# A change to a kernel

A Trainium2 kernel in Tile for eight cores. Each change is traced through the code before it is run; then its result is given, and at the end why.

## The inputs

From the reference program:

~~~python
D_MODEL = 1024
BATCH = 1
SEQ = 256
DEPTH = 2
MIX_WIDTH = D_MODEL
DA_WIDTH = MIX_WIDTH // 2
SC_WIDTH = MIX_WIDTH // 4
LRU_WIDTH = MIX_WIDTH - DA_WIDTH - SC_WIDTH
DA_HEAD_DIM = 64
DA_HEADS = DA_WIDTH // (2 * DA_HEAD_DIM)
Q_BLOCK = 128
NUM_BUCKETS = 32
MAX_DISTANCE = 128
SUBLN_EPS = 1e-5
SC_KERNEL = 3
LRU_BLOCKS = 4
LRU_BLOCK = LRU_WIDTH // LRU_BLOCKS
LRU_CONV = 4
LRU_C = 8.0
D_FF = 2816
RMS_EPS = 1e-6
NEG_INF = -1e30
IN_SPLIT_WIDTHS = (DA_WIDTH, DA_WIDTH, DA_WIDTH,
                   SC_WIDTH, SC_WIDTH, SC_WIDTH,
                   LRU_WIDTH, LRU_WIDTH)
IN_WIDTH = sum(IN_SPLIT_WIDTHS)
IN_SPLIT_POINTS = tuple(int(v) for v in np.cumsum(IN_SPLIT_WIDTHS)[:-1])
kernel_name = "hymba_diffattn_shortconv_rglru_macaron"
~~~

The reference program's inputs, by name, type and shape, before any split over the cores:

~~~text
x: bfloat16 [1, 256, 1024]
rel_bias: bfloat16 [32, 8]
ffn1_norm: bfloat16 [2, 1024]
ffn1_gate: bfloat16 [2, 1024, 2816]
ffn1_up: bfloat16 [2, 1024, 2816]
ffn1_down: bfloat16 [2, 2816, 1024]
mix_norm: bfloat16 [2, 1024]
w_in: bfloat16 [2, 1024, 2816]
w_out: bfloat16 [2, 1024, 1024]
lam_q1: bfloat16 [2, 64]
lam_k1: bfloat16 [2, 64]
lam_q2: bfloat16 [2, 64]
lam_k2: bfloat16 [2, 64]
subln_gain: bfloat16 [2, 128]
sc_conv_w: bfloat16 [2, 3, 256]
lru_conv_w: bfloat16 [2, 4, 256]
lru_conv_b: bfloat16 [2, 256]
lru_wa: bfloat16 [2, 4, 64, 64]
lru_ba: bfloat16 [2, 4, 64]
lru_wx: bfloat16 [2, 4, 64, 64]
lru_bx: bfloat16 [2, 4, 64]
lru_lambda: bfloat16 [2, 256]
ffn2_norm: bfloat16 [2, 1024]
ffn2_gate: bfloat16 [2, 1024, 2816]
ffn2_up: bfloat16 [2, 1024, 2816]
ffn2_down: bfloat16 [2, 2816, 1024]
final_norm: bfloat16 [1024]
~~~

## The kernel

This version passes the check below. Lines that stand in the diff are not repeated here, as marked.

~~~python
import math
import ml_dtypes
import numpy as np
import concourse.bass as bass
from concourse import mybir
D, S, DFF, NL = 1024, 256, 2816, 2
NC = 8
F = DFF // NC
FT = [(0, 128), (128, 128), (256, 96)]
KT = 8
C8 = ("core_a", "core_b", "hbm")
C4 = ("core_a", "core_b")
A = mybir.AluOpType
AF = mybir.ActivationFunctionType
BF = mybir.dt.bfloat16
F32 = mybir.dt.float32
I32 = mybir.dt.int32
AX = mybir.AxisListType
WM = 576
def input_shard_spec():
    s = {}
    for n in ("ffn1", "ffn2"):
        s[n + "_gate"] = (None, None, C8)
        s[n + "_up"] = (None, None, C8)
        s[n + "_down"] = (None, C8, None)
    s["w_out"] = (None, None, C8)
    s["rel_bias"] = (None, C4)
    s["lru_wa"] = (None, C4, None, "hbm")
    s["lru_wx"] = (None, C4, None, "hbm")
    s["lru_ba"] = (None, C4, "hbm")
    s["lru_bx"] = (None, C4, "hbm")
    s["lru_lambda"] = (None, C8)
    s["lru_conv_w"] = (None, None, C4)
    s["lru_conv_b"] = (None, C4)
    s["sc_conv_w"] = (None, None, C8)
    s["subln_gain"] = (None, "hbm")
    return s
def _bucket_onehot():
    n = np.maximum(np.arange(384) * -1 + 382 - 127, 0)
    nf = np.maximum(n, 1).astype(np.float32)
    large = 16 + (np.log(nf / np.float32(16)) / np.float32(math.log(8)) * np.float32(16)).astype(np.int32)
    large = np.minimum(large, 31)
    b = np.where(n < 16, n, large)
    u = 382 - np.arange(384)
    oh = np.zeros((33, 384), np.float32)
    for w in range(384):
        oh[32 if u[w] < 127 else b[w], w] = 1.0
    return oh.astype(ml_dtypes.bfloat16)
def kernel(tc, ins, outs):
    nc = tc.nc
    out = outs[0]
    V, SC, PE, GP, SP = nc.vector, nc.scalar, nc.tensor, nc.gpsimd, nc.sync
    eye = np.eye(128, dtype=np.float32)
    consts_np = np.concatenate([eye, eye[::-1], np.ones((128, 128), np.float32)], axis=1).astype(ml_dtypes.bfloat16)
    consts_d = nc.inline_tensor(consts_np, name="k_consts")
    oh_d = nc.inline_tensor(_bucket_onehot(), name="k_onehot")
    eyef_d = nc.inline_tensor(eye, name="k_eyef")
    tbl_d = nc.dram_tensor("k_bias_tbl", [2, 384], BF)
    pools = []
    def pool(name, **kw):
        p = (tc.psum_pool if kw.pop("psum", False) else tc.sbuf_pool)(name=name, **kw)
        pools.append(p)
        return p.__enter__()
    P = pool("persist", bufs=1)
    X = pool("xch", bufs=1)
    W = pool("wffn", bufs=3)
    T = pool("tmp", bufs=2)
    PG = pool("ps_gu", bufs=4, psum=True)
    PD = pool("ps_dn", bufs=2, psum=True)
    PM = pool("ps_ms", bufs=2, psum=True)
    def pt(shape, dt, name):
        return P.tile(shape, dt, name=name)
    spid = SP.partition_id()
# ... lines 74 to 79 stand in the diff
    LAST = ORDER[-1]
    a2a, agx, agy, ags = {}, {}, {}, {}
    for f, l in ORDER:
        for h in range(2):
            key = (f, l, h)
            if f == "mix":
                agy[key] = X.tile([128, NC, 128], BF, name=f"agy_{l}{h}")
            else:
                a2a[key] = X.tile([128, NC, 128], BF, name=f"a2a_{f}{l}{h}")
            agx[key] = X.tile([128, NC, 128], BF, name=f"agx_{f}{l}{h}")
            ags[key] = X.tile([128, NC, 1], F32, name=f"ags_{f}{l}{h}")
    allb = list(a2a.values()) + list(agx.values()) + list(agy.values()) + list(ags.values())
    ccm = tc.collective(replica_groups=[list(range(8))], shared_outs=[b[:] for b in allb], sems=len(allb))
    cc = ccm.__enter__()
    msm = tc.manual_schedule()
    msm.__enter__()
    semi = iter(cc.sems)
    def bcast(dst, src, **pat):
        s = next(semi)
        inc = cc.remote_dma_broadcast_einops(dst[:], src, remote_sem=s, **pat)
        cc.wait_inc(s, inc, acquire=[dst[:]])
    def gather(dst, src):
        bcast(dst, src, repeat="R p f -> S p R f")
    def alltoall(dst, src):
        bcast(dst, src, rearrange="R p S f -> S p R f")
    xr_ = ins["x"][0]
    xin = [pt([128, D], BF, f"xin{h}") for h in range(2)]
    consts = pt([128, 384], BF, "consts")
    ident, antid, ones = consts[:, 0:128], consts[:, 128:256], consts[:, 256:384]
# ... lines 109 to 146 stand in the diff
    relb = pt([33, 2], BF, "relb")
# ... lines 148 to 167 stand in the diff
    SP.dma_start(out=wax[:, :, 32:64], in_=ins["lru_wx"].rearrange("l o i j -> i (l o) j"))
    SP.dma_start(out=prow[0:8, :], in_=ins["lru_conv_w"].rearrange("l k c -> (l k) c"))
    SP.dma_start(out=prow[8:10, :], in_=ins["lru_conv_b"][:, :])
    SP.dma_start(out=prow[10:12, :], in_=ins["subln_gain"][:, :])
    SP.dma_start(out=prow[12:18, 0:32], in_=ins["sc_conv_w"].rearrange("l k c -> (l k) c"))
    SP.dma_start(out=prow[18:20, 0:32], in_=ins["lru_lambda"][:, :])
    SP.dma_start(out=prow[20:22, 0:32], in_=ins["lru_ba"].rearrange("l o c -> (l o) c"))
    SP.dma_start(out=prow[20:22, 32:64], in_=ins["lru_bx"].rearrange("l o c -> (l o) c"))
# ... lines 176 to 191 stand in the diff
    gown = {k: pt([128, 1], F32, f"gown_{k[0]}{k[1]}") for k in ORDER[1:]}
    xsg = {}
    def rms(s1, tag):
        r = T.tile([128, 1], F32, name="r", tag="r" + tag)
        GP.tensor_tensor(out=r[:], in0=s1[:], in1=neghalf[:], op=A.pow)
        return r
    def sum_stat(buf, c, tag):
        tot = T.tile([128, 1], F32, name="tot", tag="tot" + tag)
        V.tensor_reduce(out=tot[:], in_=buf[:].rearrange("p r o -> p (r o)"), axis=AX.X, op=A.add)
        s1 = T.tile([128, 1], F32, name="s1", tag="s1" + tag)
        V.tensor_scalar(out=s1[:], in0=tot[:], scalar1=c / D, scalar2=c * 1e-6, op0=A.mult, op1=A.add)
        return s1
# ... lines 204 to 218 stand in the diff
        i = ORDER.index(nxt)
        if i + 1 < len(ORDER):
            n2 = ORDER[i + 1]
            nx = T.tile([128, 128], F32, name="xsg", tag=f"xsg{h}")
            GP.tensor_scalar(out=nx[:], in0=xs, scalar1=gown[n2][:, 0:1], scalar2=None, op0=A.mult)
            xsg[h] = nx
    def ffn(f, l, h, x, s1f, state):
        key = (f, l, h)
        w, wd = wgu[f, l], wdn[f, l]
        last = (f, l) == LAST
        yield 0.0
        G = PG.tile([128, F], F32, name="G", tag="gu")
# ... lines 231 to 247 stand in the diff
            rT = PM.tile([128, 128], F32, name="rT", tag="ms")
# ... lines 249 to 275 stand in the diff
                PE.matmul(rd[:], ident, b[:, r, :], start=(r == 0), stop=(r == NC - 1))
# ... lines 277 to 283 stand in the diff
        V.tensor_tensor(out=xf[:], in0=rd[:], in1=rTs[:], op=A.add)
        xo = T.tile([128, 128], BF, name="xo", tag="xo")
        V.tensor_tensor(out=xo[:], in0=xf[:], in1=fnb[:], op=A.mult)
        gather(agx[key], xo[:])
        sqf = T.tile([128, 128], F32, name="sqf", tag="sqf")
        so = T.tile([128, 1], F32, name="so", tag="so")
        SC.activation(out=sqf[:], in_=xf[:], func=AF.Square, accum_out=so[:])
        gather(ags[key], so[:])
        yield 9.3
        s1 = sum_stat(ags[key], 1.0, "n")
        rf = rms(s1, "n")
        yield 9.6
        res = T.tile([128, D], BF, name="res", tag="res")
        bf_ = agx[key][:].rearrange("p r c -> p (r c)")
# ... lines 298 to 303 stand in the diff
    x0, s10 = [], []
    for h in range(2):
        sqx = T.tile([128, D], BF, name="sqx", tag="sqx")
        ss = T.tile([128, 1], F32, name="ss0", tag="ss0")
        SC.activation(out=sqx[:], in_=xin[h][:], func=AF.Square, accum_out=ss[:])
        s1 = pt([128, 1], F32, f"s10_{h}")
        V.tensor_scalar(out=s1[:], in0=ss[:], scalar1=4.0 / D, scalar2=4e-6, op0=A.mult, op1=A.add)
        s10.append(s1)
        xg = pt([128, KT, 128], BF, f"xg{h}")
        for j in range(2):
            tp = PG.tile([128, 4, 128], BF, name="tp", tag="gu")
            for k in range(4):
                PE.transpose(tp[:, k, :], xin[h][:, 128 * (4 * j + k):128 * (4 * j + k) + 128], ident)
            V.tensor_tensor(out=xg[:, 4 * j:4 * j + 4, :], in0=tp[:], in1=gcol[:, 4 * j:4 * j + 4].unsqueeze(2).to_broadcast([128, 4, 128]), op=A.mult)
        x0.append(xg)
    def prep0():
        yield 3.0
        gp2 = PM.tile([128, 48], BF, name="gp2", tag="ms")
        PE.transpose(gp2[:], gn[:], ident[0:48, 0:48])
        V.tensor_copy(out=gcol[:, 16:48], in_=gp2[:, 16:48])
        for k in ORDER[1:]:
            V.tensor_copy(out=gown[k][:], in_=gcol[:, bass.ds(vpid + GC[k], 1)])
        for h in range(2):
            op_ = PM.tile([128, 128], BF, name="op_", tag="ms")
            PE.transpose(op_[:], xown[:, h, :], ident)
            V.tensor_copy(out=xres[:, 128 * h:128 * h + 128], in_=op_[:])
            nx = T.tile([128, 128], F32, name="xsg", tag=f"xsg{h}")
            V.tensor_scalar(out=nx[:], in0=op_[:], scalar1=gown[ORDER[1]][:, 0:1], scalar2=None, op0=A.mult)
            xsg[h] = nx
    pc = pt([64, 40], F32, "pc")
    pcb = pt([64, 2], BF, "pcb")
    sp4 = pt([32, NL], F32, "sp4")
    nsp4 = pt([32, NL], F32, "nsp4")
    nl = pt([128, NL], F32, "nl")
    sg = pt([64, NL], F32, "sg")
    wg4, bgh, scd = [], [], []
    def prep1():
        yield 5.0
        pps = PM.tile([64, 40], BF, name="pps", tag="ms")
        PE.transpose(pps[:], prow[:], ident[0:40, 0:40])
        V.tensor_copy(out=pc[:], in_=pps[:])
        V.tensor_copy(out=pcb[:], in_=pps[:, 8:10])
        tps = PM.tile([2, 384], F32, name="tps", tag="ms")
# ... lines 347 to 355 stand in the diff
        u1 = pt([32, NL], F32, "u1")
        cr = pt([32, NL], F32, "cr")
        rec = pt([32, NL], F32, "rec")
        lnu = pt([32, NL], F32, "lnu")
        lmb = pc[0:32, 18:20]
        V.tensor_scalar(out=ab[:], in0=lmb, scalar1=-1.0, scalar2=None, op0=A.mult)
        V.tensor_tensor(out=ab[:], in0=ab[:], in1=lmb, op=A.max)
        SC.activation(out=ex[:], in_=ab[:], func=AF.Exp, scale=-1.0)
        V.tensor_scalar(out=u1[:], in0=ex[:], scalar1=1.0, scalar2=None, op0=A.add)
        V.tensor_scalar(out=cr[:], in0=u1[:], scalar1=-1.0, scalar2=None, op0=A.add)
        V.tensor_tensor(out=cr[:], in0=ex[:], in1=cr[:], op=A.subtract)
        V.reciprocal(out=rec[:], in_=u1[:])
        V.tensor_tensor(out=cr[:], in0=cr[:], in1=rec[:], op=A.mult)
        lp = pt([128, 2, NL, 64], F32, "lp")
        V.tensor_tensor(out=lp[:, 0], in0=lamt[:, 0], in1=lamt[:, 1], op=A.mult)
        V.tensor_tensor(out=lp[:, 1], in0=lamt[:, 2], in1=lamt[:, 3], op=A.mult)
        ls = pt([128, 2, NL], F32, "ls")
        V.tensor_reduce(out=ls[:], in_=lp[:], axis=AX.X, op=A.add)
        SC.activation(out=ls[:], in_=ls[:], func=AF.Exp)
        SC.activation(out=lnu[:], in_=u1[:], func=AF.Ln)
        V.tensor_tensor(out=nl[:], in0=ls[:, 1, :], in1=ls[:, 0, :], op=A.subtract)
        for l in range(NL):
            li = 0.8 - 0.6 * math.exp(-0.3 * l)
            V.tensor_scalar(out=nl[:, l:l + 1], in0=nl[:, l:l + 1], scalar1=-li, scalar2=None, op0=A.add)
            V.tensor_scalar(out=sg[:, l:l + 1], in0=pc[:, 10 + l:11 + l], scalar1=1.0 - li, scalar2=None, op0=A.mult)
        V.tensor_tensor(out=lnu[:], in0=lnu[:], in1=cr[:], op=A.add)
        V.tensor_scalar(out=ab[:], in0=lmb, scalar1=-1.0, scalar2=0.0, op0=A.mult, op1=A.max)
        V.tensor_tensor(out=lnu[:], in0=lnu[:], in1=ab[:], op=A.add)
        V.tensor_scalar(out=sp4[:], in0=lnu[:], scalar1=4.0, scalar2=None, op0=A.mult)
        V.tensor_scalar(out=nsp4[:], in0=lnu[:], scalar1=-4.0, scalar2=None, op0=A.mult)
        yield 6.0
        for l in range(NL):
            yield 6.0 + l
            w = pt([64, 4, 96], BF, f"wg4_{l}")
            wraw = pt([64, 96], BF, f"wraw_{l}")
            GP.tensor_copy(out=wraw[:, 0:64], in_=wax[:, l, :])
            V.tensor_copy(out=wraw[:, 64:96], in_=consts[0:64, bass.ds(vhf * 32, 32)])
            for k in range(4):
                V.tensor_scalar(out=w[:, k, :], in0=wraw[:], scalar1=pc[:, 4 * l + k:4 * l + k + 1], scalar2=None, op0=A.mult)
            wg4.append(w)
            bp = PM.tile([96, 1], F32, name="bp", tag="ms")
            PE.matmul(bp[:], wraw[:], pcb[:, l:l + 1], start=True, stop=True)
            b1 = pt([96, 1], F32, f"b1_{l}")
            V.tensor_scalar(out=b1[0:64], in0=bp[0:64], scalar1=pc[0:64, 20 + l:21 + l], scalar2=0.5, op0=A.add, op1=A.mult)
            V.tensor_copy(out=b1[64:96], in_=bp[64:96])
            bgh.append(b1)
            s = pt([32, 3, 32], BF, f"scd_{l}")
            for k in range(3):
                V.tensor_scalar(out=s[:, k, :], in0=consts[0:32, 0:32], scalar1=pc[0:32, 12 + 3 * l + k:13 + 3 * l + k], scalar2=None, op0=A.mult)
            scd.append(s)
    mst = []
    def mix_state(l):
        st = dict(za=[], v=[], lxs=pt([64, 3 + S], BF, f"lxs{l}"), hs=pt([32, S], F32, f"hs{l}"), cx=pt([32, 2 + S], BF, f"cx{l}"))
        GP.memset(st["lxs"][:, 0:3], 0.0)
        GP.memset(st["cx"][:, 0:2], 0.0)
        mst.append(st)
    def mixer(l, h, x, s1f, state):
        key = ("mix", l, h)
        w = wmx[l]
        o0 = 128 * h
        yield 0.0
        if h == 0:
            mix_state(l)
            V.tensor_scalar(out=w[:, :, 0:128], in0=w[:, :, 0:128], scalar1=0.125, scalar2=None, op0=A.mult)
        st = mst[l]
# ... lines 421 to 448 stand in the diff
        for m in range(2):
            PE.matmul(LL[m][:], antid, bm[:, m, 256 - nk:256], start=True, stop=False)
        for bk in range(nb):
# ... lines 452 to 566 stand in the diff
        for i, (f, l) in enumerate(ORDER):
            off = OFF[i] if h else 0.0
            gen = mixer(l, h, x, s1f, None) if f == "mix" else ffn(f, l, h, x, s1f, None)
            for dt in gen:
                yield t + off + dt
            t += DUR[f]
            key = (f, l, h)
            x = agx[key]
            if i + 1 < len(ORDER):
# ... lines 576 to 586 stand in the diff
        t = next(g, None)
        if t is not None:
            heap.append((t, i))
    while heap:
        heap.sort()
        t, i = heap.pop(0)
        t = next(gens[i], None)
        if t is not None:
            heap.append((t, i))
    msm.__exit__(None, None, None)
    ccm.__exit__(None, None, None)
    for p in reversed(pools):
        p.__exit__(None, None, None)
~~~

## The check

Each version is built for the chip and then run in the instruction-level simulator with its race detector on. The run must end, and the outputs must be finite and agree with the reference within bounds. A version can fail by a data race, a semaphore race, a deadlock, NaN or inf, wrong values, a read of memory that it has not written, or a refusal by the build. The simulator fills memory that was never written with NaN and refuses most reads of bytes that still belong to an earlier tile. Tile gives a tile its slot at its first write; tiles of one tag take their slots in the order in which the code first writes them, while other ready work may be reordered; a deadlock over slots is found when the kernel is built.

## Change 1, to the kernel above

~~~diff
--- before.py
+++ after.py
@@ -74,6 +74,8 @@
     sh = SP.snap(spid // 2)
     vpid = V.partition_id()
     vhf = V.snap(vpid % 2)
+    apid = SC.partition_id()
+    ahf = SC.snap(apid % 2)
     ORDER = []
     for l in range(NL):
         ORDER += [("ffn1", l), ("mix", l), ("ffn2", l)]
@@ -109,38 +111,62 @@
     gn = pt([48, 128], BF, "gn")
     GN = ("ffn1_norm", "mix_norm", "ffn2_norm")
     wgu, wdn, wmx, wo = {}, {}, {}, {}
-    def load_gu(f, l, split=False):
-        t = W.tile([128, KT, 2 * F], BF, name=f"wgu_{f}{l}", tag="wgu")
+    from concourse.mybir import DependencyClass, DependencyInfo, DependencyReason
+    loads = []
+    def queue(cost, fn):
+        loads.append((cost, fn))
+    def issue(budget, after=None):
+        first = True
+        while loads and budget > 0:
+            cost, fn = loads.pop(0)
+            ins_ = fn()
+            if first and after is not None:
+                tc.add_manual_dep(ins_.ins, after.ins.name, DependencyInfo(DependencyClass.Sync, DependencyReason.SCHED_ONLY), reason="load pacing")
+            first = False
+            budget -= cost
+    def qload(cost, out, in_):
+        queue(cost, lambda: SP.dma_start(out=out, in_=in_))
+    def load_gu(f, l):
+        def first():
+            t = W.tile([128, KT, 2 * F], BF, name=f"wgu_{f}{l}", tag="wgu")
+            wgu[f, l] = t
+            return t
         g = ins[f + "_gate"][l].rearrange("(k p) c -> p k c", p=128)
         u = ins[f + "_up"][l].rearrange("(k p) c -> p k c", p=128)
         for base, src in ((0, g), (F, u)):
             for k in range(0, KT, 2):
-                SP.dma_start(out=t[:, k:k + 2, base:base + F], in_=src[:, k:k + 2, :])
-        wgu[f, l] = t
+                def go(base=base, src=src, k=k):
+                    t = wgu[f, l] if (f, l) in wgu else first()
+                    return SP.dma_start(out=t[:, k:k + 2, base:base + F], in_=src[:, k:k + 2, :])
+                queue(0.54, go)
     def load_dn(f, l):
-        t = W.tile([128, 3, D], BF, name=f"wdn_{f}{l}", tag="wdn")
         d = ins[f + "_down"][l]
         for i, (o, n) in enumerate(FT):
-            SP.dma_start(out=t[0:n, i, :], in_=d[o:o + n, :])
-        wdn[f, l] = t
+            def go(i=i, o=o, n=n):
+                if (f, l) not in wdn:
+                    wdn[f, l] = W.tile([128, 3, D], BF, name=f"wdn_{f}{l}", tag="wdn")
+                return SP.dma_start(out=wdn[f, l][0:n, i, :], in_=d[o:o + n, :])
+            queue(0.75, go)
     def load_mx(l):
         t = pt([128, KT, WM], BF, f"wmx_{l}")
         w = ins["w_in"][l].rearrange("(k p) c -> p k c", p=128)
-        sl = lambda o, src, n: SP.dma_start(out=t[:, :, o:o + n], in_=w[:, :, src])
+        sl = lambda o, src, n, c: qload(c, t[:, :, o:o + n], w[:, :, src])
+        for o, base in ((0, 0), (128, 512)):
+            for j in range(2):
+                qload(0.73, t[:, 4 * j:4 * j + 4, o:o + 128], w[:, 4 * j:4 * j + 4, bass.ds(base + sh * 128, 128)])
+        sl(512, bass.ds(2304 + sh * 64, 64), 64, 0.73)
+        for j in range(3):
+            sl(256 + 32 * j, bass.ds(1536 + 256 * j + spid * 32, 32), 32, 0.45)
+        sl(256 + 96, bass.ds(2560 + spid * 32, 32), 32, 0.45)
         for j in range(2):
-            for o, base in ((0, 0), (128, 512), (384, 1024)):
-                SP.dma_start(out=t[:, 4 * j:4 * j + 4, o:o + 128], in_=w[:, 4 * j:4 * j + 4, bass.ds(base + sh * 128, 128)])
-        sl(512, bass.ds(2304 + sh * 64, 64), 64)
-        for j in range(3):
-            sl(256 + 32 * j, bass.ds(1536 + 256 * j + spid * 32, 32), 32)
-        sl(256 + 96, bass.ds(2560 + spid * 32, 32), 32)
+            qload(0.73, t[:, 4 * j:4 * j + 4, 384:512], w[:, 4 * j:4 * j + 4, bass.ds(1024 + sh * 128, 128)])
         wmx[l] = t
     def load_wo(l):
         t = pt([128, NC, 128], BF, f"wo_{l}")
         w = ins["w_out"][l]
-        SP.dma_start(out=t[0:64, :, :], in_=w[0:512, :].rearrange("(r p) c -> p r c", p=64))
-        SP.dma_start(out=t[64:96, :, :], in_=w[512:768, :].rearrange("(r p) c -> p r c", p=32))
-        SP.dma_start(out=t[96:128, :, :], in_=w[768:1024, :].rearrange("(r p) c -> p r c", p=32))
+        qload(0.73, t[0:64, :, :], w[0:512, :].rearrange("(r p) c -> p r c", p=64))
+        qload(0.36, t[64:96, :, :], w[512:768, :].rearrange("(r p) c -> p r c", p=32))
+        qload(0.36, t[96:128, :, :], w[768:1024, :].rearrange("(r p) c -> p r c", p=32))
         wo[l] = t
     neghalf = pt([128, 1], F32, "neghalf")
     V.memset(neghalf[:], -0.5)
@@ -148,20 +174,24 @@
     V.memset(relb[:], -1.0e30)
     prow = pt([40, 64], BF, "prow")
     V.memset(prow[:], 0.0)
+    warm = pt([128, 512], BF, "warm")
+    V.memset(warm[:], 1.0)
     SP.dma_start(out=xin[0][:], in_=xr_[0:128, :])
     SC.dma_start(out=consts[:], in_=consts_d[:, :])
     SC.dma_start(out=gn[0:16, :], in_=ins[GN[0]].rearrange("l (k p) -> (l k) p", p=128))
+    SP.dma_start(out=xin[1][:], in_=xr_[128:256, :])
     load_gu("ffn1", 0)
-    SP.dma_start(out=xin[1][:], in_=xr_[128:256, :])
+    load_dn("ffn1", 0)
+    issue(100)
     for i in (1, 2):
         SC.dma_start(out=gn[16 * i:16 * i + 16, :], in_=ins[GN[i]].rearrange("l (k p) -> (l k) p", p=128))
-    load_dn("ffn1", 0)
     xown = pt([128, 2, 128], BF, "xown")
     SP.dma_start(out=xown[:], in_=xr_.rearrange("(h p) d -> p h d", p=128)[:, :, bass.ds(spid * 128, 128)])
-    load_mx(0)
     oh = pt([33, 384], BF, "oh")
     wax = pt([64, NL, 64], BF, "wax")
     lamt = pt([128, 4, NL, 64], BF, "lamt")
+    load_mx(0)
+    issue(2.9)
     SP.dma_start(out=relb[0:32, :], in_=ins["rel_bias"][:, :])
     SP.dma_start(out=oh[:], in_=oh_d[:, :])
     SP.dma_start(out=wax[:, :, 0:32], in_=ins["lru_wa"].rearrange("l o i j -> i (l o) j"))
@@ -176,16 +206,17 @@
     for i, n in enumerate(("lam_q1", "lam_k1", "lam_q2", "lam_k2")):
         SP.dma_start(out=lamt[:, i, :, :], in_=ins[n].rearrange("(o l) d -> o l d", o=1).to_broadcast([128, NL, 64]))
     bm = pt([128, 2, 256], BF, "bm")
-    def load_rest():
-        load_wo(0)
-        load_gu("ffn2", 0)
-        load_dn("ffn2", 0)
-        load_gu("ffn1", 1)
-        load_dn("ffn1", 1)
-        load_mx(1)
-        load_wo(1)
+    issue(100)
+    load_wo(0)
+    load_gu("ffn2", 0)
+    load_dn("ffn2", 0)
+    load_gu("ffn1", 1)
+    load_dn("ffn1", 1)
+    load_mx(1)
+    load_wo(1)
     eyef = pt([128, 128], F32, "eyef")
     fnb = pt([128, 128], BF, "fnb")
+    BUDGET = 1.8
     gcol = pt([128, 48], F32, "gcol")
     GC = {("ffn1", 0): 0, ("ffn1", 1): 8, ("mix", 0): 16, ("mix", 1): 24, ("ffn2", 0): 32, ("ffn2", 1): 40}
     xres = pt([128, S], F32, "xres")
@@ -204,15 +235,16 @@
     def update(rd, h, key, nxt, g0):
         xs = xres[:, 128 * h:128 * h + 128]
         xo = T.tile([128, 128], BF, name="xo", tag="xo")
-        V.scalar_tensor_tensor(out=xo[:], in0=rd[:], scalar=gown[nxt][:, 0:1], in1=xsg[h][:], op0=A.mult, op1=A.add)
+        xi = V.scalar_tensor_tensor(out=xo[:], in0=rd[:], scalar=gown[nxt][:, 0:1], in1=xsg[h][:], op0=A.mult, op1=A.add)
         gather(agx[key], xo[:])
+        issue(BUDGET, xi)
         V.tensor_tensor(out=xs, in0=rd[:], in1=xs, op=A.add)
-        yield g0 + 0.3
+        yield g0 + 0.4
         sq = T.tile([128, 128], BF, name="sq", tag="sq")
         SC.activation(out=sq[:], in_=xs, func=AF.Square)
         st = PM.tile([128, 1], F32, name="st", tag="ms")
         PE.matmul(st[:], sq[:], ones[:, 0:1], start=True, stop=True)
-        yield g0 + 0.6
+        yield g0 + 0.65
         so = T.tile([128, 1], F32, name="so", tag="so")
         SC.copy(out=so[:], in_=st[:])
         gather(ags[key], so[:])
@@ -231,17 +263,17 @@
         U = PG.tile([128, F], F32, name="U", tag="gu")
         for k in range(KT):
             PE.matmul(G[:], x[:, k, :], w[:, k, 0:F], start=(k == 0), stop=(k == KT - 1))
-        yield 0.8
+        yield 0.7
         s1 = s1f()
         rh = rms(s1, "n")
         r2 = T.tile([128, 1], F32, name="r2", tag="r2")
         V.reciprocal(out=r2[:], in_=s1[:])
-        yield 1.3
+        yield 1.45
         for k in range(KT):
             PE.matmul(U[:], x[:, k, :], w[:, k, F:2 * F], start=(k == 0), stop=(k == KT - 1))
         th = T.tile([128, F], F32, name="th", tag="th")
         SC.activation(out=th[:], in_=G[:], func=AF.Tanh, scale=rh[:, 0:1])
-        yield 1.9
+        yield 2.2
         mm_ = T.tile([128, F], F32, name="mm_", tag="mm_")
         V.scalar_tensor_tensor(out=mm_[:], in0=th[:], scalar=1.0, in1=G[:], op0=A.add, op1=A.mult)
         if last:
@@ -249,27 +281,32 @@
             PE.transpose(rT[:], xres[:, 128 * h:128 * h + 128], eyef[:])
             rTs = pt([128, 128], F32, f"rTs{h}")
             SC.copy(out=rTs[:], in_=rT[:])
-        yield 2.5
+        yield 2.9
         hh = T.tile([128, F], BF, name="hh", tag="hh")
         hT = T.tile([128, 3, 128], BF, name="hT", tag="hT")
-        for i, (o, n) in enumerate(FT):
-            V.scalar_tensor_tensor(out=hh[:, o:o + n], in0=mm_[:, o:o + n], scalar=r2[:, 0:1], in1=U[:, o:o + n], op0=A.mult, op1=A.mult)
-        for i, (o, n) in enumerate(FT):
-            tp = PM.tile([128, 128], BF, name="hTp", tag="ms")
-            PE.transpose(tp[0:n, :], hh[:, o:o + n], ident)
-            SC.copy(out=hT[0:n, i, :], in_=tp[0:n, :])
+        tp = PM.tile([128, 3, 128], BF, name="hTp", tag="ms")
+        for a_, b_ in ((0, 128), (128, F)):
+            V.scalar_tensor_tensor(out=hh[:, a_:b_], in0=mm_[:, a_:b_], scalar=r2[:, 0:1], in1=U[:, a_:b_], op0=A.mult, op1=A.mult)
         yield 3.2
+        PE.transpose(tp[:, 0, :], hh[:, 0:128], ident)
+        SC.copy(out=hT[:, 0, :], in_=tp[:, 0, :])
+        PE.transpose(tp[:, 1, :], hh[:, 128:256], ident)
+        PE.transpose(tp[0:96, 2, :], hh[:, 256:F], ident)
+        SC.copy(out=hT[:, 1, :], in_=tp[:, 1, :])
+        SC.copy(out=hT[0:96, 2, :], in_=tp[0:96, 2, :])
+        yield 3.8
         Dp = [PD.tile([128, 512], F32, name="Dp", tag="dn") for _ in range(2)]
         for i, (o, n) in enumerate(FT):
             for j in range(2):
                 PE.matmul(Dp[j][:], hT[0:n, i, :], wd[0:n, i, 512 * j:512 * j + 512], start=(i == 0), stop=(i == 2))
-        yield 4.4
+        yield 5.2
         pay = T.tile([128, NC, 128], BF, name="pay", tag="pay")
         SC.copy(out=pay[:, 0:4, :], in_=Dp[0][:].rearrange("p (r c) -> p r c", r=4))
-        V.tensor_copy(out=pay[:, 4:8, :], in_=Dp[1][:].rearrange("p (r c) -> p r c", r=4))
+        pi = V.tensor_copy(out=pay[:, 4:8, :], in_=Dp[1][:].rearrange("p (r c) -> p r c", r=4))
         b = a2a[key]
         alltoall(b, pay[:])
-        yield 7.0
+        issue(BUDGET, pi)
+        yield 7.5
         rd = PM.tile([128, 128], F32, name="rd", tag="ms")
         for r in range(NC):
             if last:
@@ -277,7 +314,7 @@
             else:
                 PE.matmul(rd[:], b[:, r, :], ident, start=(r == 0), stop=(r == NC - 1))
         if not last:
-            yield from update(rd, h, key, ORDER[ORDER.index((f, l)) + 1], 7.5)
+            yield from update(rd, h, key, ORDER[ORDER.index((f, l)) + 1], 8.1)
             return
         yield 7.5
         xf = T.tile([128, 128], F32, name="xf", tag="xf")
@@ -298,6 +335,9 @@
         V.tensor_scalar(out=res[:, 0:640], in0=bf_[:, 0:640], scalar1=rf[:, 0:1], scalar2=None, op0=A.mult)
         SC.activation(out=res[:, 640:D], in_=bf_[:, 640:D], func=AF.Copy, scale=rf[:, 0:1])
         SP.dma_start(out=out[0, 128 * h:128 * h + 128, :], in_=res[:])
+    for i in range(8):
+        wp = PD.tile([128, 512], F32, name="wp", tag="dn")
+        PE.matmul(wp[:], warm[:, 0:128], warm[:], start=True, stop=True)
     gps = PM.tile([128, 48], BF, name="gps", tag="ms")
     PE.transpose(gps[:, 0:16], gn[0:16, :], ident[0:16, 0:16])
     V.tensor_copy(out=gcol[:, 0:16], in_=gps[:, 0:16])
@@ -347,9 +387,8 @@
         PE.matmul(tps[:], relb[:], oh[:], start=True, stop=True)
         tsb = pt([2, 384], BF, "tsb")
         SC.copy(out=tsb[:], in_=tps[:])
-        SP.dma_start(out=tbl_d[:, :], in_=tsb[:])
-        SP.dma_start(out=bm[:], in_=bass.AP(tbl_d, 0, [[1, 128], [384, 2], [1, 256]]))
-        load_rest()
+        SC.dma_start(out=tbl_d[:, :], in_=tsb[:])
+        SC.dma_start(out=bm[:], in_=bass.AP(tbl_d, 0, [[1, 128], [384, 2], [1, 256]]))
         yield 5.5
         ab = pt([32, NL], F32, "ab")
         ex = pt([32, NL], F32, "ex")
@@ -421,28 +460,35 @@
         Z = PG.tile([128, 3, 128], F32, name="Z", tag="gu")
         ZL = PM.tile([64, 128], F32, name="ZL", tag="ms")
         Vp = PD.tile([128, 128], F32, name="Vp", tag="dn")
-        for i in (0, 1, 2):
+        def zmm(i):
             for k in range(KT):
                 PE.matmul(Z[:, i, :], w[:, k, 128 * i:128 * i + 128], x[:, k, :], start=(k == 0), stop=(k == KT - 1))
-        yield 0.8
+        zmm(0)
+        zmm(1)
+        yield 0.7
         s1 = s1f()
         r = rms(s1, "n")
-        dg = T.tile([128, 128], BF, name="dg", tag="dg")
-        V.tensor_scalar(out=dg[:], in0=ident, scalar1=r[:, 0:1], scalar2=None, op0=A.mult)
-        yield 1.5
+        yield 1.05
         for k in range(KT):
             PE.matmul(ZL[:], w[:, k, 512:576], x[:, k, :], start=(k == 0), stop=(k == KT - 1))
-        yield 2.0
+        yield 1.6
+        dg = T.tile([128, 128], BF, name="dg", tag="dg")
+        SC.activation(out=dg[:], in_=ident, func=AF.Copy, scale=r[:, 0:1])
+        zmm(2)
+        yield 2.1
         rp = PG.tile([128, 128], F32, name="rp", tag="gu")
         PE.matmul(rp[:], ones, dg[:], start=True, stop=True)
         R = T.tile([128, 128], F32, name="R", tag="R")
         SC.copy(out=R[:], in_=rp[:])
         for k in range(KT):
             PE.matmul(Vp[:], x[:, k, :], w[:, k, 384:512], start=(k == 0), stop=(k == KT - 1))
-        yield 2.4
+        yield 2.45
         za = pt([128, 3, 128], BF, f"za_{l}{h}")
         V.tensor_tensor(out=za[:, 0:2, :], in0=Z[:, 0:2, :], in1=R[:].unsqueeze(1).to_broadcast([128, 2, 128]), op=A.mult)
         st["za"].append(za)
+        lxs = st["lxs"]
+        V.tensor_tensor(out=lxs[:, 3 + o0:3 + o0 + 128], in0=ZL[:], in1=R[0:64], op=A.mult)
+        yield 2.8
         nb = h + 1
         nk = 128 * nb
         LL = [PG.tile([128, nk], F32, name="L0", tag="gu"), PG.tile([128, nk], F32, name="L1", tag="gu")]
@@ -452,115 +498,108 @@
             for m in range(2):
                 PE.matmul(LL[m][:, 128 * bk:128 * bk + 128], za[64 * m:64 * m + 64, 0, :], st["za"][bk][64 * m:64 * m + 64, 1, :],
                           start=False, stop=(bk == nb - 1))
-        lxs = st["lxs"]
-        V.tensor_tensor(out=lxs[:, 3 + o0:3 + o0 + 128], in0=ZL[:], in1=R[0:64], op=A.mult)
         V.tensor_tensor(out=za[:, 2, :], in0=Z[:, 2, :], in1=R[:], op=A.mult)
         vt = pt([128, 128], BF, f"vt_{l}{h}")
         SC.activation(out=vt[:], in_=Vp[:], func=AF.Copy, scale=r[:, 0:1])
         st["v"].append(vt)
-        pay = T.tile([128, 128], BF, name="payy", tag="payy")
-        yield 3.0
         g = PD.tile([96, 128], F32, name="g", tag="dn")
         for k in range(4):
             PE.matmul(g[:], wg4[l][:, k, :], lxs[:, k + o0:k + o0 + 128], start=(k == 0), stop=(k == 3))
-        cx = st["cx"]
-        V.tensor_tensor(out=cx[:, 2 + o0:2 + o0 + 128], in0=za[32:64, 2, :], in1=za[64:96, 2, :], op=A.mult)
+        pay = T.tile([128, 128], BF, name="payy", tag="payy")
+        yield 3.2
         sm = lambda nm, dt=F32: T.tile([32, 128], dt, name=nm, tag=nm)
-        tr, ti, xr = sm("tr"), sm("ti"), sm("xrb")
-        SC.activation(out=tr[:], in_=g[0:32], func=AF.Tanh, scale=0.5, bias=bgh[l][0:32, 0:1])
         mx = T.tile([128, 2], F32, name="mx", tag="mx")
         pr = T.tile([128, 2, 256], F32, name="pr", tag="pr")
         sm2 = T.tile([128, 2], F32, name="sm2", tag="sm2")
         V.tensor_reduce(out=mx[:, 0:1], in_=LL[0][:], axis=AX.X, op=A.max, negate=True)
         V.tensor_reduce(out=mx[:, 1:2], in_=LL[1][:], axis=AX.X, op=A.max, negate=True)
+        tri = T.tile([64, 128], F32, name="tri", tag="tri")
+        xr = sm("xrb")
+        SC.activation(out=tri[:], in_=g[0:64], func=AF.Tanh, scale=0.5, bias=bgh[l][0:64, 0:1])
         SC.activation(out=pr[:, 0, 0:nk], in_=LL[0][:], func=AF.Exp, bias=mx[:, 0:1], accum_out=sm2[:, 0:1])
         SC.activation(out=pr[:, 1, 0:nk], in_=LL[1][:], func=AF.Exp, bias=mx[:, 1:2], accum_out=sm2[:, 1:2])
+        cx = st["cx"]
+        V.tensor_tensor(out=cx[:, 2 + o0:2 + o0 + 128], in0=za[32:64, 2, :], in1=za[64:96, 2, :], op=A.mult)
         th, a = sm("lth"), sm("a")
-        SC.activation(out=th[:], in_=tr[:], func=AF.Tanh, scale=sp4[:, l:l + 1], bias=sp4[:, l:l + 1])
-        SC.activation(out=ti[:], in_=g[32:64], func=AF.Tanh, scale=0.5, bias=bgh[l][32:64, 0:1])
-        SC.activation(out=xr[:], in_=g[64:96], func=AF.Identity, bias=bgh[l][64:96, 0:1])
-        SC.activation(out=a[:], in_=tr[:], func=AF.Exp, scale=nsp4[:, l:l + 1], bias=nsp4[:, l:l + 1])
+        SC.activation(out=th[:], in_=tri[0:32], func=AF.Tanh, scale=sp4[:, l:l + 1], bias=sp4[:, l:l + 1])
         gp = za[96:128, 2, :]
         g2 = sm("g2")
-        lgb = sm("lgb")
-        SC.copy(out=lgb[:], in_=gp)
         SC.activation(out=g2[:], in_=gp, func=AF.Square)
-        GP.tensor_scalar(out=g2[:], in0=g2[:], scalar1=0.044715, scalar2=1.0, op0=A.mult, op1=A.add)
-        GP.tensor_tensor(out=g2[:], in0=g2[:], in1=lgb[:], op=A.mult)
-        yield 4.0
+        yield 3.9
         cp = PM.tile([32, 128], F32, name="cp", tag="ms")
         for k in range(3):
             PE.matmul(cp[:], scd[l][:, k, :], cx[:, k + o0:k + o0 + 128], start=(k == 0), stop=(k == 2))
+        SC.activation(out=xr[:], in_=g[64:96], func=AF.Identity, bias=bgh[l][64:96, 0:1])
+        SC.activation(out=a[:], in_=tri[0:32], func=AF.Exp, scale=nsp4[:, l:l + 1], bias=nsp4[:, l:l + 1])
+        wv = sm("wv")
+        V.scalar_tensor_tensor(out=wv[:], in0=th[:], scalar=1.0, in1=th[:], op0=A.add, op1=A.mult)
+        V.scalar_tensor_tensor(out=g2[:], in0=g2[:], scalar=1.0 / 0.044715, in1=gp, op0=A.add, op1=A.mult)
+        yield 4.4
         rs = T.tile([128, 1], F32, name="rs", tag="rs")
         rt = T.tile([128, 1], F32, name="rt", tag="rt")
         V.reciprocal(out=rs[:], in_=sm2[:, 1:2])
+        yi, y0 = sm("yi", I32), sm("y0", I32)
+        V.tensor_scalar(out=yi[:], in0=wv[:].bitcast(I32), scalar1=1, scalar2=None, op0=A.logical_shift_right)
         V.tensor_scalar(out=rt[:], in0=rs[:], scalar1=sm2[:, 0:1], scalar2=nl[:, l:l + 1], op0=A.mult, op1=A.mult)
+        V.tensor_scalar(out=y0[:], in0=yi[:], scalar1=-1.0, scalar2=float(0x5F3759DF), op0=A.mult, op1=A.add)
+        y = y0[:].bitcast(F32)
+        ysq = sm("ysq")
+        SC.activation(out=ysq[:], in_=y, func=AF.Square)
+        SC.activation(out=g2[:], in_=g2[:], func=AF.Tanh, scale=0.7978845608028654 * 0.044715)
         at = T.tile([128, 256], BF, name="at", tag="at")
         V.scalar_tensor_tensor(out=at[:, 0:nk], in0=pr[:, 1, 0:nk], scalar=rt[:, 0:1], in1=pr[:, 0, 0:nk], op0=A.mult, op1=A.add)
-        es = T.tile([128, 1], F32, name="es", tag="es")
-        V.tensor_scalar(out=es[:], in0=sm2[:, 0:1], scalar1=sm2[:, 0:1], scalar2=1e-5, op0=A.mult, op1=A.mult)
-        yield 4.6
+        yield 5.1
         tp = PM.tile([128, 2, 128], BF, name="atp", tag="ms")
         for bk in range(nb):
             PE.transpose(tp[:, bk, :], at[:, 128 * bk:128 * bk + 128], ident)
         ats = T.tile([128, 2, 128], BF, name="ats", tag="ats")
         SC.copy(out=ats[:, 0:nb, :], in_=tp[:, 0:nb, :])
-        wv = sm("wv")
-        V.scalar_tensor_tensor(out=wv[:], in0=th[:], scalar=1.0, in1=th[:], op0=A.add, op1=A.mult)
-        yi = sm("yi", I32)
-        V.tensor_scalar(out=yi[:], in0=wv[:].bitcast(I32), scalar1=1, scalar2=None, op0=A.logical_shift_right)
-        y0 = sm("y0", I32)
-        V.tensor_scalar(out=y0[:], in0=yi[:], scalar1=-1.0, scalar2=float(0x5F3759DF), op0=A.mult, op1=A.add)
-        gx = sm("gx")
-        GP.tensor_scalar(out=ti[:], in0=ti[:], scalar1=1.0, scalar2=math.sqrt(0.5), op0=A.add, op1=A.mult)
-        GP.tensor_tensor(out=gx[:], in0=ti[:], in1=xr[:], op=A.mult)
-        SC.activation(out=g2[:], in_=g2[:], func=AF.Tanh, scale=0.7978845608028654)
-        yield 5.0
+        es = T.tile([128, 1], F32, name="es", tag="es")
+        V.tensor_scalar(out=es[:], in0=sm2[:, 0:1], scalar1=sm2[:, 0:1], scalar2=1e-5, op0=A.mult, op1=A.mult)
+        wn, pn, yn = sm("wn"), sm("pn"), sm("yn")
+        V.tensor_tensor(out=wn[:], in0=ysq[:], in1=wv[:], op=A.mult)
+        V.scalar_tensor_tensor(out=pn[:], in0=wn[:], scalar=-10.0 / 3.0, in1=wn[:], op0=A.add, op1=A.mult)
+        yield 5.6
         o = PM.tile([128, 128], F32, name="o", tag="ms")
         for bk in range(nb):
             PE.matmul(o[:], ats[:, bk, :], st["v"][bk][:], start=(bk == 0), stop=(bk == nb - 1))
         os_ = T.tile([128, 128], F32, name="os_", tag="os_")
         ss = T.tile([128, 1], F32, name="ss", tag="ss")
         SC.activation(out=os_[:], in_=o[:], func=AF.Square, accum_out=ss[:])
-        y = y0[:].bitcast(F32)
+        V.scalar_tensor_tensor(out=yn[:], in0=pn[:], scalar=5.0, in1=y, op0=A.add, op1=A.mult)
         V.tensor_tensor(out=pay[64:96, :], in0=cp[:], in1=za[0:32, 2, :], op=A.mult)
-        def newton(it, y):
-            t1 = sm("nt1")
-            V.scalar_tensor_tensor(out=t1[:], in0=y, scalar=-0.5, in1=y, op0=A.mult, op1=A.mult)
-            V.tensor_tensor(out=t1[:], in0=t1[:], in1=wv[:], op=A.mult)
-            yn = sm(f"ny{it}")
-            V.scalar_tensor_tensor(out=yn[:], in0=t1[:], scalar=1.5, in1=y, op0=A.add, op1=A.mult)
-            return yn[:]
-        y = newton(0, y)
+        yield 6.0
         s1o = T.tile([128, 1], F32, name="s1o", tag="s1o")
         V.scalar_tensor_tensor(out=s1o[:], in0=ss[:], scalar=1.0 / 128, in1=es[:], op0=A.mult, op1=A.add)
         ro = rms(s1o, "o")
-        GP.tensor_scalar(out=g2[:], in0=g2[:], scalar1=1.0, scalar2=0.5, op0=A.add, op1=A.mult)
-        GP.tensor_tensor(out=g2[:], in0=g2[:], in1=lgb[:], op=A.mult)
-        y = newton(1, y)
-        yield 6.5
+        gx = sm("gx")
+        V.scalar_tensor_tensor(out=gx[:], in0=tri[32:64], scalar=1.0, in1=xr[:], op0=A.add, op1=A.mult)
+        pm, bb = sm("pm"), sm("bb")
+        V.scalar_tensor_tensor(out=pm[:], in0=th[:], scalar=math.sqrt(0.5) * 0.375, in1=yn[:], op0=A.mult, op1=A.mult)
+        V.tensor_tensor(out=bb[:], in0=pm[:], in1=gx[:], op=A.mult)
+        yield 6.7
         on = T.tile([128, 64], BF, name="on", tag="on")
-        V.tensor_scalar(out=on[:], in0=o[:, bass.ds(vhf * 64, 64)], scalar1=ro[:, 0:1], scalar2=None, op0=A.mult)
-        otp = PM.tile([64, 128], BF, name="otp", tag="ms")
-        PE.transpose(otp[:], on[:], ident)
-        SC.activation(out=pay[0:64, :], in_=otp[:], func=AF.Copy, scale=sg[:, l:l + 1])
-        pm = sm("pm")
-        V.tensor_tensor(out=pm[:], in0=th[:], in1=y, op=A.mult)
-        bb = sm("bb")
-        V.tensor_tensor(out=bb[:], in0=pm[:], in1=gx[:], op=A.mult)
+        SC.activation(out=on[:], in_=o[:, bass.ds(ahf * 64, 64)], func=AF.Copy, scale=ro[:, 0:1])
         hs = st["hs"]
         init = 0.0 if h == 0 else hs[:, 127:128]
         V.tensor_tensor_scan(out=hs[:, o0:o0 + 128], data0=a[:], data1=bb[:], initial=init, op0=A.mult, op1=A.add)
-        V.tensor_tensor(out=pay[96:128, :], in0=g2[:], in1=hs[:, o0:o0 + 128], op=A.mult)
+        g3 = sm("g3")
+        V.scalar_tensor_tensor(out=g3[:], in0=g2[:], scalar=1.0, in1=gp, op0=A.add, op1=A.mult)
+        V.scalar_tensor_tensor(out=pay[96:128, :], in0=g3[:], scalar=0.5, in1=hs[:, o0:o0 + 128], op0=A.mult, op1=A.mult)
+        yield 7.0
+        otp = PM.tile([64, 128], BF, name="otp", tag="ms")
+        PE.transpose(otp[:], on[:], ident)
+        oi = SC.activation(out=pay[0:64, :], in_=otp[:], func=AF.Copy, scale=sg[:, l:l + 1])
         gather(agy[key], pay[:])
-        yield 9.0
+        issue(BUDGET, oi)
+        yield 9.2
         Y = agy[key]
         rd = PM.tile([128, 128], F32, name="rdm", tag="ms")
         for k in range(NC):
             PE.matmul(rd[:], wo[l][:, k, :], Y[:, k, :], start=(k == 0), stop=(k == NC - 1))
-        yield from update(rd, h, key, ORDER[ORDER.index(("mix", l)) + 1], 9.5)
-    DUR = {"ffn1": 9.5, "ffn2": 9.5, "mix": 11.5}
-    OFF = [2.6, 4.0, 5.0, 5.0, 5.0, 5.0]
+        yield from update(rd, h, key, ORDER[ORDER.index(("mix", l)) + 1], 9.8)
+    DUR = {"ffn1": 10.8, "ffn2": 10.8, "mix": 11.6}
+    OFF = [1.5, 2.5, 4.5, 5.4, 5.4, 5.4]
     def stream(h):
         t = 0.0
         x, s1f = x0[h], (lambda: s10[h])
@@ -576,11 +615,11 @@
                 c = 1.0 if ORDER[i + 1][0] == "mix" else 4.0
                 s1f = lambda key=key, c=c: sum_stat(ags[key], c, "n")
     def late_loads():
-        yield 10.0
+        yield 30.0
         load_gu("ffn2", 1)
         load_dn("ffn2", 1)
-        SP.dma_start(out=eyef[:], in_=eyef_d[:, :])
-        SP.dma_start(out=fnb[:], in_=ins["final_norm"].rearrange("(o d) -> o d", o=1)[:, bass.ds(spid * 128, 128)].to_broadcast([128, 128]))
+        qload(0.2, eyef[:], eyef_d[:, :])
+        qload(0.2, fnb[:], ins["final_norm"].rearrange("(o d) -> o d", o=1)[:, bass.ds(spid * 128, 128)].to_broadcast([128, 128]))
     gens = [stream(0), stream(1), prep0(), prep1(), late_loads()]
     heap = []
     for i, g in enumerate(gens):
~~~

### Trace

1. Inventory, in diff order.
   - `apid`/`ahf`: ACT's own partition register.
   - Weight DMAs become closures in `loads`, popped by `issue(budget, after)`; the first popped DMA gets a manual edge to `after`.
   - `warm` [128,512] and eight matmuls on tag "dn".
   - `update`, `ffn`: new yields; one `hTp` [128,3,128] on "ms"; `issue` calls.
   - The `tbl_d`/`bm` DMAs move to ACT.
   - `mixer`: reordered; `tri` replaces `tr`/`ti`; one third-order step replaces two Newton steps; `lgb` is gone.
   - `DUR`, `OFF` and late loads change.

2. Is each weight queued and issued before the lookup `w, wd = wgu[f, l], wdn[f, l]` and before its reader? Costs queued after the prologue: wo0 .73+.36+.36; gu 8×.54; dn 3×.75; gu 8×.54; dn 3×.75; mx1 4×.73, .73, 4×.45, 2×.73; wo1 1.45. Issue times are, in an ffn, base+5.2 and +7.5; in a mixer, +7.0 and +9.2; h=1 adds OFF. Bases are 0, 10.8, 22.4, 33.2, 44.0, 55.6.
   - 5.2 pops wo0 and 1 gu. 6.7 pops 4 gu. 7.5 pops 3 gu and 1 dn. 9.0 pops 2 dn and 1 gu of ffn1_1.
   - 17.8 pops 4 gu. 20.0 pops 3 gu and 1 dn. 20.3 pops 2 dn and 1 mx.
   - 22.5 pops 3 mx. 27.6 pops 4 mx. 29.9 pops the last 3 mx.
   - 32.1 pops wo1 and 1 gu of ffn2_1. 34.4 pops 4 gu. 38.4 pops 3 gu and 1 dn. 40.7 pops 2 dn, `eyef`, `fnb`.
   
   The ffn2_0 lookup comes at 21.25, when the stream resumes from the mixer's last yield; its last load was popped at 9.0. ffn1_1 is complete at 20.3, before its lookup near 31.15. ffn2_1 and `eyef` are complete at 40.7, before 54.45. `wo[1]` is issued at 32.1 and read at 53.2. No key is missing and no read precedes its write.

3. Prologue loads. `issue(100)` empties the ffn1_0 queue; `issue(2.9)` pops four mx pieces (2.92); the later `issue(100)` takes the rest before any stream runs. Closures bind `k`, `base`, `i`, `o`, `n` as defaults, and `qload` binds its arguments by call. The late binding worry closes there.

4. Tag "wgu", 3 slots: ffn1_0, ffn2_0, ffn1_1, then ffn2_1 first written at 32.1. That one needs ffn1_0's slot, whose last reader was written near 2.95. "wdn" is the same, its last reader at 5.3.

5. The pacing edge: `tc.add_manual_dep(ins_.ins, after.ins.name, ...)`. `after` is `xi`, `pi` or `oi`, always written earlier than the DMA. Does that DMA feed `after`? The loads serve later matmuls, so no cycle arises in that direction. How the builder treats `SCHED_ONLY` with `Sync` is not shown; this stays a residual.

6. Tag "dn", 2 slots. The warm tiles have no reader and the same engine overwrites. In ffn1_0, h0 `Dp` is written at 3.8 and read at 5.2; h1 writes at 1.5+3.8 = 5.3, after the reads. Mixer 0: `Vp` 2.1–2.8, `g` 2.8–3.9 for h0; h1 4.6–5.3 and 5.3–6.4. The later offsets are wider. Two suffice.

7. Tag "gu", 4 slots. Mixer 0 at 2.8: h0 `Z` is still to be read, h1 `Z` was written at 2.5, and `L0`, `L1` come now, exactly 4. h1's `rp` comes at 4.6, after the L tiles' reads at 3.2. In ffn1_0 at 1.5, G0, U0 and G1 are 3; U1 comes at 2.95, after U0's read at 2.9. It fits with nothing to spare.

8. Tag "ms", 2 slots. Mixer 0: h1 `ZL` 3.55–4.95 beside h0 `cp` 3.9–5.6; `atp` at 5.1 finds `ZL` finished. At 5.6 `o` joins `cp`, which is read in that segment. h1 `cp` at 6.4 joins `o`, which ends at 6.7; `otp` follows at 7.0. h1 `o` lives 8.1–9.2 while h0 `rd` comes at 9.2: two. Mixer 1 (5.4): `ZL` 6.45–7.85 with `o` until 6.7, then `otp` at 7.0; `cp` 9.3–11.0 with `st` 10.2–10.45, then `atp` at 10.5. The previous ffn's `rd` at 2.1 sits beside `ZL` 1.05–2.45. No third live tile.

9. PSUM sharing. `hTp` takes 768 bytes of one bank; PE writes slice 1 after ACT reads slice 0. Both are accesses to one tile in one bank, and the framework serializes such pairs of engines. Rows 96–127 of slice 2 are never written, and the copy reads only `tp[0:96, 2, :]`. `zmm(2)` runs with `start=True` after slices 0 and 1 are complete; the Trainium skill's PSUM page says that clears bits in the bank, not data, and nothing accumulates there later.

10. Operand starts. `g2` starts at partition 0 and `gp = za[96:128]` at 96, now both SBUF inputs of `V.scalar_tensor_tensor`; likewise `tri[32:64]` with `xr`. The Trainium skill's VectorE page says the compiler back end refuses differing starts (NCC_IBIR297) for this op and for `tensor_tensor` alike. The version that passes has `in0=za[32:64, 2, :], in1=za[64:96, 2, :]` on VectorE, the same listed class, so this check's build evidently lets it through; the framework adds waits for the hang. The risk is small, not nil. Removing `lgb` leaves GpSimd no reader of `gp`.

11. Arithmetic. y(15−10w+3w²)/8 equals 0.375·y·(5+(w−10/3)w): `pn`, `yn` and the 0.375 in `pm` match. A seed error near 3.4% cubed times 2.5 is about 1e-4. At `wv`=0, y is about 1.3e19 and its square 1.7e38, finite. `tri[0:64]` uses `b1[0:64]`, already halved. GELU: (g²+1/0.044715)·g with scale 0.79788·0.044715 is identical; the 0.5 sits in the last product. √0.5 moved into `pm`.

12. New reads. `on` takes its half with `ahf`, from the same partition id as `vhf`. `pay` rows 0:64, 64:96 and 96:128 are all written before `gather`. `tri`, `ysq`, `g3` and `dg` are written before being read. `r` lives 0.7–2.8 and h1 has the second buffer. `tbl_d` is written and then read on ACT; only the issuing engine changed, and the dependence comes from tracked accesses, though how a raw AP is tracked is not printed.

13. Forecast. The riskiest new accesses are the paced weight tiles; the count in step 2 closes them, with every pop ahead of its lookup. The exact fit of four "gu" tiles also holds. What remains is the manual edge's semantics and the mixed-quadrant operands. The version is expected to pass.

Verdict before the run: it passes the check (chance of passing: 80 in 100).

### Result

The version passed the check.

## Why change 1 passed

A near version deadlocked:

~~~text
concourse.bass_interp.DeadlockException: Deadlock detected!
Tile Dp_399 (needed by I-401, InstMatmult from kernel.py::301) is waiting for a slot of tag 'dn' of pool 'ps_dn' (bufs=2); all of that tag's slots are held by Dp_385, Dp_386.
If the tiles on a line above must be live at the same time, raise bufs= for their tag or give some of them another tag.
Core 0, ins I-402, InstMatmult from kernel.py::301 deadlocked waiting for instruction I-401, InstMatmult from kernel.py::301 to start in instruction I-402
Core 0, ins I-403, InstMatmult from kernel.py::301 deadlocked waiting for instruction I-402, InstMatmult from kernel.py::301 to start in instruction I-403
[cut]
~~~

From that version to this one:

~~~diff
--- before.py
+++ after.py
@@ -500,10 +500,10 @@
                           start=False, stop=(bk == nb - 1))
         V.tensor_tensor(out=za[:, 2, :], in0=Z[:, 2, :], in1=R[:], op=A.mult)
+        vt = pt([128, 128], BF, f"vt_{l}{h}")
+        SC.activation(out=vt[:], in_=Vp[:], func=AF.Copy, scale=r[:, 0:1])
+        st["v"].append(vt)
         g = PD.tile([96, 128], F32, name="g", tag="dn")
         for k in range(4):
             PE.matmul(g[:], wg4[l][:, k, :], lxs[:, k + o0:k + o0 + 128], start=(k == 0), stop=(k == 3))
-        vt = pt([128, 128], BF, f"vt_{l}{h}")
-        SC.activation(out=vt[:], in_=Vp[:], func=AF.Copy, scale=r[:, 0:1])
-        st["v"].append(vt)
         pay = T.tile([128, 128], BF, name="payy", tag="payy")
         yield 3.2
@@ -524,5 +524,5 @@
         SC.activation(out=th[:], in_=tri[0:32], func=AF.Tanh, scale=sp4[:, l:l + 1], bias=sp4[:, l:l + 1])
         gp = za[96:128, 2, :]
-        g2, lgb = sm("g2"), sm("lgb")
+        g2 = sm("g2")
         SC.activation(out=g2[:], in_=gp, func=AF.Square)
         yield 3.9
@@ -600,5 +600,5 @@
         yield from update(rd, h, key, ORDER[ORDER.index(("mix", l)) + 1], 9.8)
     DUR = {"ffn1": 10.8, "ffn2": 10.8, "mix": 11.6}
-    OFF = [0.75, 2.5, 4.5, 5.4, 5.4, 5.4]
+    OFF = [1.5, 2.5, 4.5, 5.4, 5.4, 5.4]
     def stream(h):
         t = 0.0
~~~

The fit that the message points at is tag `dn`, with `PD = pool("ps_dn", bufs=2, psum=True)`. Each `ffn` stream first writes two `Dp` tiles after `yield 3.8`. Their only readers, the two copies into `pay`, are written after `yield 5.2`.

Here `OFF = [1.5, 2.5, 4.5, 5.4, 5.4, 5.4]` puts the second stream's first-FFN `Dp` writes at 1.5 + 3.8 = 5.3. That is 0.1 behind the first stream's copies at 5.2, so both slots are free.

The near version had `OFF = [0.75, ...]`: 0.75 + 3.8 = 4.55, which comes before 5.2. The code then asks for a third `Dp` while both earlier ones still await their readers. The message says this: `Dp_399` waits for a slot of tag `dn`, "all of that tag's slots are held by Dp_385, Dp_386". That these are the two streams' tiles of the first FFN is likely; the message names no stream.

The deciding rule is in the message: live tiles of a tag may not exceed `bufs`. That the copies written later cannot be placed ahead of the waiting matmul under `tc.manual_schedule()` is likely, and not printed. Later FFN offsets, 4.5 and 5.4, give 8.3 and 9.2, well past 5.2. The other differing lines do not touch `Dp`: `lgb` was unused, and writing `vt` before `g` only ends the life of `Vp` sooner, where `Vp` and `g` together already fit two slots.

The trace in hindsight. Step 6 decided it: it set h1's `Dp` at "1.5+3.8 = 5.3, after the reads", the very margin the near version lacked. The pops in step 2 and the fits in steps 7 and 8 recount as stated; step 8 works through the mixers and does not list the `ms` tiles of `prep0`, `prep1` or `hTp`, each of which is written and last read within one segment.

Steps 5 and 12 rested on unprinted builder behaviour: the manual edge and the tracking of the raw access pattern on `tbl_d`. The pass settles both for this build and simulator. It also shows the check accepts the mixed start partitions of step 10; on a chip that stays open, since the VectorE page has the back end refusing them.

To carry over. When a change shifts the offset between two interleaved streams that share a PSUM tag under a manual schedule, compare the time the second stream first writes its tiles with the time the first stream's last readers are written, and count live tiles against `bufs`.
